# A change to a kernel

A Trainium2 kernel in raw Bass. Each change is traced through the code before it is run; then its result is given, and at the end why.

## The inputs

From the reference program:

~~~python
D_MODEL = 2048
BATCH = 1
SEQ = 256
DEPTH = 1
HEAD_DIM = 128
A_HEADS = 12
DILATED_PATTERNS = ((128, 1), (512, 4), (2048, 16))
B_HEADS = 8
M_HEADS = 4
M_HEAD_DIM = 256
MEM_LEN = 256
A_WIDTH = A_HEADS * HEAD_DIM
B_WIDTH = B_HEADS * HEAD_DIM
M_WIDTH = M_HEADS * M_HEAD_DIM
N_BRANCH = 3
BLK = 128
REL_BUCKETS = 32
REL_MAX_DIST = 2048
EPS = 1e-6
IN_WIDTHS = (A_WIDTH, A_WIDTH, A_WIDTH, A_WIDTH,
             B_WIDTH, B_WIDTH, B_WIDTH, B_WIDTH, B_HEADS,
             M_WIDTH, M_WIDTH, N_BRANCH * D_MODEL)
IN_COLS = 4 * A_WIDTH + 4 * B_WIDTH + B_HEADS + 2 * M_WIDTH + N_BRANCH * D_MODEL
kernel_name = "hybrid_gated_dilated_fox_memory_block"
_drawn_inputs = setup_inputs
def setup_inputs(seed: int = 0) -> dict:
    key = jax.random.key(seed)
    ks = jax.random.split(key, 20)
    f32 = jnp.float32
    def gain(k, shape):
        return 1.0 + 0.02 * jax.random.normal(k, shape, f32)
    return {
        "x": jax.random.normal(ks[0], (BATCH, SEQ, D_MODEL), f32),
        "mem": jax.random.normal(ks[1], (BATCH, MEM_LEN, D_MODEL), f32),
        "norm_g": gain(ks[2], (DEPTH, D_MODEL)),
        "mem_norm_g": gain(ks[3], (DEPTH, D_MODEL)),
        "w_in": jax.random.normal(ks[4], (DEPTH, D_MODEL, IN_COLS), f32) * D_MODEL ** -0.5,
        "b_forget": jnp.linspace(2.0, 6.0, B_HEADS, dtype=f32)[None]
                    + 0.1 * jax.random.normal(ks[5], (DEPTH, B_HEADS), f32),
        "b_gate": 0.02 * jax.random.normal(ks[6], (DEPTH, N_BRANCH, D_MODEL), f32),
        "rel_bias": 0.1 * jax.random.normal(ks[7], (REL_BUCKETS, A_HEADS), f32),
        "q_norm_a": gain(ks[8], (DEPTH, HEAD_DIM)),
        "k_norm_a": gain(ks[9], (DEPTH, HEAD_DIM)),
        "q_norm_b": gain(ks[10], (DEPTH, HEAD_DIM)),
        "k_norm_b": gain(ks[11], (DEPTH, HEAD_DIM)),
        "q_norm_m": gain(ks[12], (DEPTH, M_HEAD_DIM)),
        "k_norm_m": gain(ks[13], (DEPTH, M_HEAD_DIM)),
        "w_mem_kv": jax.random.normal(ks[14], (DEPTH, D_MODEL, 2 * M_WIDTH), f32) * D_MODEL ** -0.5,
        "w_proj_a": jax.random.normal(ks[15], (DEPTH, A_WIDTH, D_MODEL), f32) * A_WIDTH ** -0.5,
        "w_proj_b": jax.random.normal(ks[16], (DEPTH, B_WIDTH, D_MODEL), f32) * B_WIDTH ** -0.5,
        "w_proj_m": jax.random.normal(ks[17], (DEPTH, M_WIDTH, D_MODEL), f32) * M_WIDTH ** -0.5,
        "w_out": jax.random.normal(ks[18], (DEPTH, D_MODEL, D_MODEL), f32) * D_MODEL ** -0.5,
    }
def setup_inputs(seed=0):
    import zlib
    import numpy as np
    out = dict(_drawn_inputs(seed))
    spreads = {}
    factors = {'norm_g': 8.0,
     'mem_norm_g': 8.0,
     'b_gate': 8.0,
     'rel_bias': 8.0,
     'q_norm_a': 8.0,
     'k_norm_a': 8.0,
     'q_norm_b': 8.0,
     'k_norm_b': 8.0,
     'q_norm_m': 8.0,
     'k_norm_m': 8.0}
    for name, (base, spread) in spreads.items():
        noise = np.random.default_rng([zlib.crc32(name.encode()), seed]).standard_normal(out[name].shape)
        drawn = base * np.exp(spread * noise) if base else spread * noise
        out[name] = __import__('jax').numpy.asarray(drawn.astype(out[name].dtype))
    for name, factor in factors.items():
        out[name] = (out[name] * factor).astype(out[name].dtype)
    return out
~~~

## The kernel

This version passes the check below. Parts that the changes do not touch are left out, as marked.

~~~python
import math
import numpy as np
import concourse.bass as bass
from concourse import mybir
from concourse.alu_op_type import AluOpType as ALU
F32 = mybir.dt.float32
F32R = mybir.dt.float32r
ACT = mybir.ActivationFunctionType
AX = mybir.AxisListType
P = 128
D = 2048
S = 256
TT = S // P
KT = D // P
CW = 512
# ... lines 16 to 27 left out
UK = 2
RING = 4
CU = KT // UK
BODY_U = 4 * CU
PROJ_K = (MW // P, AW // P, BW // P)
MERGE_U = 3 * CU + sum(PROJ_K) // UK
M_GROUPS = MW // CW
A_GROUPS = AW // CW
B_GROUPS = BW // CW
AB_GROUPS = A_GROUPS + B_GROUPS
GROUPS = M_GROUPS + AB_GROUPS
LAST_M = M_GROUPS
NCH = D // CW
OZ_M, OZ_A, OZ_B = 0, PROJ_K[0], PROJ_K[0] + PROJ_K[1]
SEG = 3 * P
S_SCORES = 1
S_PV = 14
U_Z = (2, 3)
U_LOGITS = (3, 5)
U_PROBS = (4, 6)
U_OZ = (17, 18)
U_SQ = (10, 18)
U_NORM = (13, 21)
U_TURN = (15, 23)
U_SCALE = 22
U_BIAS = 28
U_CROW = (27, 28)
U_FORGET = (30, 31)
L_TURN = (11, 15)
U_PROBT = 9
U_PCOPY = 14
L_PROBT = 8
L_OZT = 13
L_MERGEDT = 10
U_OZT = 19
U_QSPLIT, U_KSPLIT, U_VSPLIT, U_PSPLIT = 24, 29, 30, 15
M_LATER = 3
U_SPLIT = (26, 27)
U_MERGEDT = 24
# ... lines 67 to 73 stand in the diff
U_MEM_SQ = (11, 12)
U_LAST_MIX, U_LAST_TURN, L_LAST_TURN, U_LAST_SPLIT = (1, 2), 3, 5, (9, 10)
OUT_RUNS = ((0, 0, 12), (1, 0, 12), (0, 12, KT), (1, 12, KT), (2, 0, KT), (3, 0, KT))
OUT_UNITS = [(n, k) for n, k0, k1 in OUT_RUNS for k in range(k0, k1, UK)]
OUT_END = [max(s for s, (m, _) in enumerate(OUT_UNITS) if m == n) + 1 for n in range(D // CW)]
U_RESULT = ((15, 15), (18, 19), (26, 27))
U_STORE = (18, 21, 29)
U_V = (27, 28)
U_GATHER = (14, 17)
U_GATHER_LATER = ((8, 11), (13, 16))
S_BLOCKS = 4
# ... lines 85 to 92 stand in the diff
                PAIR_LOADS.append(("s", 0, 2 * at))
            PAIR_UNITS.append(("s", at, q, len(PAIR_LOADS) - 1))
        else:
            k = PAIR_C + UK * sum(u[0] == "c" and u[1] == at for u in PAIR_UNITS)
            if k % LK == 0:
                PAIR_LOADS.append(("c", at, k))
            PAIR_UNITS.append(("c", at, k, PAIR_LOADS.index(("c", at, k // LK * LK))))
PAIR_LEN = len(PAIR_UNITS)
PAIR_S_END = max(i for i, u in enumerate(PAIR_UNITS) if u[0] == "s") + 1
PAIR_U = PAIR_LEN + CU + sum(PROJ_K) // UK
LOADS = MERGE_U // 2
def pair_load(s):
    return PAIR_UNITS[s][3] if s < PAIR_LEN else len(PAIR_LOADS) + (s - PAIR_LEN) // 2
PAIR_END = [max(s for s in range(PAIR_U) if pair_load(s) == i) for i in range(LOADS)]
def merge_start(m0, n):
    return m0 if fixed(n, 0) else m0 + n * PAIR_U - (PAIR_U - MERGE_U)
def last_use(slot, n):
    return max(x for x in range(n) if x % RING == slot)
def fixed(n, value):
    return isinstance(n, int) and n == value
def hybrid_block(nc, x, mem, norm_g, mem_norm_g, w_in, b_forget, b_gate, rel_bias,
                 q_norm_a, k_norm_a, q_norm_b, k_norm_b, q_norm_m, k_norm_m,
                 w_mem_kv, w_proj_a, w_proj_b, w_proj_m, w_out, consts, onehot, out):
    def sb(name, shape, dt=F32):
        return nc.alloc_sbuf_tensor(name, shape, dt)
    hT = [sb("hT_hi", [P, KT, S], F32R), sb("hT_lo", [P, KT, S], F32R)]
    mT = [sb("mT_hi", [P, KT, S], F32R), sb("mT_lo", [P, KT, S], F32R)]
    ozT = [sb("ozT_hi", [P, sum(PROJ_K), S], F32R), sb("ozT_lo", [P, sum(PROJ_K), S], F32R)]
    raw = sb("w_raw", [P, RING, LK, CW])
    whi = sb("w_hi", [P, RING, UK, CW], F32R)
    wlo = sb("w_lo", [P, RING, UK, CW], F32R)
    group = sb("group", [P, 8 * 1024])
    def part(at, n):
        return group[:, at:at + n]
    qT = part(0, 1024).rearrange("p (t b s) -> p t b s", t=TT, b=4)
    kT = part(1024, 1024).rearrange("p (i t b s) -> p t b i s", i=4, t=TT, b=4)
# ... lines 129 to 142 left out
    gx_rows = part(0, P)[0:KT]
    x_sb = part(2 * D, 2 * D).rearrange("p (t d) -> p t d", t=TT)
    split_q, split_k, split_v, split_p = ([o[:, at:at + 4].rearrange("p k s -> p (k s)") for o in ozT]
                                          for at in (12, 16, 20, 24))
# ... lines 147 to 151 left out
    mem_landed = [part(at, 1024) for at in (2048, 3072, 5120, 3072)]
# ... lines 153 to 155 left out
    gates = [part(at, 1024).rearrange("p (t c) -> p t c", t=TT) for at in (4096, 1024, 2048)]
# ... lines 157 to 170 left out
    vec_rows = sb("vec_rows", [8 + KT, P])
# ... lines 172 to 174 left out
    wf = sb("wf", [P, KT, B_HEADS])
    wf_both = ozT[0][:, 0, 0:KT * 2 * B_HEADS].rearrange("p (k h) -> p k h", k=KT)
# ... lines 177 to 181 left out
    gx = sb("gx", [P, KT])
    gm = sb("gm", [P, KT])
# ... lines 184 to 202 left out
                 for k, n in prob_blocks.items()}
    means_dram = nc.dram_tensor("mem_means", (4, TT, 32), F32, kind="Internal").ap()
    mem_dram = [nc.dram_tensor(f"turned_mem_{c}", (P, 4, 256), F32, kind="Internal").ap() for c in range(4)]
    acc = [[nc.alloc_psum_tensor(f"acc{c}{t}", [P, CW], F32) for t in range(TT)] for c in range(2)]
    side = [nc.alloc_psum_tensor(f"side{i}", [P, CW], F32) for i in range(4)]
    x_banks = side + acc[1] + side[0:2]
    p1, p3, p5, p7 = side
    p2, p4, p6, c22 = acc[0][0], acc[0][1], acc[1][0], acc[1][1]
    def x_bank(k):
        return (acc[1][0] if k == 1 else x_banks[k // 2])[:, k % 2 * S:k % 2 * S + S]
    sem = nc.alloc_semaphore
    load_in = [sem(f"load_in{i}") for i in range(RING)]
    x_in = [sem(f"x_in{i}") for i in range(len(U_X))]
    first_tile_in, first_half_in = [sem(f"first_tile_in{i}") for i in range(UK)], sem("first_half_in")
    g_in, vec_in, rel_in, mem_in = sem("g_in"), sem("vec_in"), sem("rel_in"), [sem(f"mem_in{i}") for i in range(2)]
    ident_in, cst_in = sem("ident_in"), sem("cst_in")
    bf_in, wf_in = sem("bf_in"), sem("wf_in")
    hi_done, lo_done, unit_used = sem("hi_done"), sem("lo_done"), sem("unit_used")
    tail_done = sem("tail_done")
    chunk_taken = sem("chunk_taken")
    scores_done, logits_done, probs_done = sem("scores_done"), sem("logits_done"), sem("probs_done")
    probT_copied, pv_done = sem("probT_copied"), sem("pv_done")
    mq_hi, mq_lo, mk_hi, mk_lo = sem("mq_hi"), sem("mq_lo"), sem("mk_hi"), sem("mk_lo")
    mv_hi, mv_lo, mp_hi, mp_lo = sem("mv_hi"), sem("mv_lo"), sem("mp_hi"), sem("mp_lo")
    inv_done, rden_done, oz_done = sem("inv_done"), sem("rden_done"), sem("oz_done")
    oz_turned, oz_out, oz_in = sem("oz_turned"), sem("oz_out"), sem("oz_in")
    oz_hi, oz_lo = sem("oz_hi"), sem("oz_lo")
    m_turned, m_out, m_in = sem("m_turned"), sem("m_out"), sem("m_in")
    squares, sums, means, roots = sem("squares"), sem("sums"), sem("means"), sem("roots")
    turned, turn_out = sem("turned"), sem("turn_out")
    prob_turned, prob_out, prob_in = sem("prob_turned"), sem("prob_out"), sem("prob_in")
    qT_in, kT_in, q_scaled = sem("qT_in"), sem("kT_in"), sem("q_scaled")
    z_tanh, gains_set = sem("z_tanh"), sem("gains_set")
    bias_in, bias_out, forget_out = sem("bias_in"), sem("bias_out"), sem("forget_out")
    gb_in, gate_tanh = sem("gb_in"), sem("gate_tanh")
    mixed, m_hi, m_lo = sem("mixed"), sem("m_hi"), sem("m_lo")
    res_in, out_sem = sem("res_in"), sem("out_sem")
    t13_done, t2_done, t4_done = sem("t13_done"), sem("t2_done"), sem("t4_done")
    p1_copied, folded, token_sum = sem("p1_copied"), sem("folded"), sem("token_sum")
    pair_in = [sem(f"pair_in{i}") for i in range(2)]
    ts_hi, ts_lo = sem("ts_hi"), sem("ts_lo")
    pre = {n: sem("pre_" + n) for n in (
        "half rel gains gxT gx gm sumx0 sumx1 sumx meanx rootx halfx xT x_hi x_lo wf_hi wf_lo dvec dvec_sb dvec_out w_hi w_lo "
        "summ meanm means_out means_in rootm mem_turned mem_out mem_back0 mem_back1 mem_back2 mem_back3 mT_hi mT_lo "
        "fbT fbT_sb fb vb v0 v1 vneg e u ln log1p lf ccol ccol_sb crow_sb crow_out crow_in0 crow_in1 fbias").split()}
    x_v = x.rearrange("b (t p) d -> (b p) t d", p=P)
    mem_v = mem.rearrange("b (t p) d -> (b p) t d", p=P)
    out_v = out.rearrange("b (t p) d -> (b p) t d", p=P)
    x_c = x.rearrange("b (t p) d -> (b p) t d", p=P)
    w_in_v = w_in.rearrange("l (k p) n -> (l p) k n", p=P)
    w_kv_v = w_mem_kv.rearrange("l (k p) n -> (l p) k n", p=P)
    w_pa = w_proj_a.rearrange("l (k p) n -> (l p) k n", p=P)
    w_pb = w_proj_b.rearrange("l (k p) n -> (l p) k n", p=P)
    w_pm = w_proj_m.rearrange("l (k p) n -> (l p) k n", p=P)
    w_o = w_out.rearrange("l (k p) n -> (l p) k n", p=P)
    def body_chunks(kind, b):
        if kind == "m":
            return [(w_in_v[:, :, M0:], b * CW), (w_kv_v, b * CW), (w_kv_v[:, :, MW:], b * CW),
                    (w_in_v[:, :, M0 + MW:], b * CW)]
        if kind == "a":
            return [(w_in_v[:, :, i * AW:], b * CW) for i in range(4)]
        return [(w_in_v[:, :, B0 + i * BW - A_GROUPS * CW:], b * CW) for i in range(4)]
    gate_pair = w_in_v[:, :, G0:G0 + 2 * D].rearrange("p k (g c) -> p k g c", g=2)
    def x_cols(b):
        return slice(X_COLS[b], X_COLS[b + 1])
    block = nc.Block()
    with block as block:
        @block.sync
        def _(sp):
            sp.dma_start(ident, consts[:, 0:P]).then_inc(ident_in, 16)
            sp.dma_start(gx_rows, norm_g.rearrange("l (k p) -> (l k) p", p=P)).then_inc(g_in, 16)
            def load(view, col, k, slot):
                sp.dma_start(raw[:, slot], view[:, k:k + LK, bass.ds(col, CW)]).then_inc(load_in[slot], 16)
            def mem_half(i):
                cols = slice(i * D // 2, (i + 1) * D // 2)
                sp.dma_start(mem_sb[:, :, cols], mem_v[:, :, cols]).then_inc(mem_in[i], 16)
            def sp_x(b):
                sp.dma_start(x_sb[:, :, x_cols(b)], x_v[:, :, x_cols(b)]).then_inc(x_in[b], 16)
            def loads(chunks, u0, before, beside=None):
                i = 0
                for view, col, tiles in chunks:
                    for k in range(0, tiles, LK):
                        slot = i % RING
                        if i >= RING:
                            sp.wait_ge(lo_done, u0 + 2 * (i - RING) + 2)
                        elif before is not None:
                            sp.wait_ge(lo_done, u0 + 2 * (last_use(slot, before) - before) + 2)
                        if before is None and i == 0:
                            sp.dma_start(raw[:, 0, 1], view[:, 1, bass.ds(col, CW)]).then_inc(first_tile_in[1], 16)
                            sp_x(1)
                            sp.dma_start(raw[:, 0, UK:], view[:, UK:LK, bass.ds(col, CW)]).then_inc(load_in[0], 16)
                            sp_x(2)
                        elif before is None and i == 1:
                            sp.dma_start(raw[:, 1, 0:UK], view[:, k:k + UK, bass.ds(col, CW)])\
                              .then_inc(first_half_in, 16)
                            sp.dma_start(raw[:, 1, UK:], view[:, k + UK:k + LK, bass.ds(col, CW)])\
# ... lines 299 to 301 left out
                        else:
                            load(view, col, k, slot)
                        if before is None and i == 3:
                            sp.wait_ge(pre["gx"], 1)
                            mem_half(0)
                        if before is None and i == 5:
                            mem_half(1)
                            sp.dma_start(cst[:, P:], consts[:, P:]).then_inc(cst_in, 16)
                        if beside is not None:
# ... lines 311 to 363 left out
            def body(kind, g, b, u0, before):
# ... lines 365 to 387 left out
                    if not fixed(g, 0):
                        oz_turn(g - 1, i)
                loads([(w, c, KT) for w, c in body_chunks(kind, b)], u0, before, beside)
            body("a", 0, 0, 0, None)
            for b in range(M_GROUPS):
                body("m", b + 1, b, (b + 1) * BODY_U, 2 * CU)
            ab0 = M_GROUPS * BODY_U
            for b in range(1, A_GROUPS):
                body("a", b + M_GROUPS, b, ab0 + b * BODY_U, 2 * CU)
            with sp.Fori(A_GROUPS, AB_GROUPS) as b:
                body("b", b + M_GROUPS, b, ab0 + b * BODY_U, 2 * CU)
            def merge_first(u0):
                views = [(w_in_v[:, :, G0 + i * D:], KT) for i in (2, 0, 1)]
                views += [(w_pm, PROJ_K[0]), (w_pa, PROJ_K[1]), (w_pb, PROJ_K[2])]
                def beside(i):
                    prob_turn("last", GROUPS - 1, i)
                    oz_turn(GROUPS - 1, i)
                loads([(w, 0, tiles) for w, tiles in views], u0, 2 * CU, beside)
            def merge(n, u0):
                c = (n - 1) * CW
                rest = [(w_in_v[:, :, G0 + 2 * D:], KT), (w_pm, PROJ_K[0]), (w_pa, PROJ_K[1]), (w_pb, PROJ_K[2])]
                rest = [(w, k) for w, tiles in rest for k in range(0, tiles, LK)]
                for i in range(LOADS):
                    slot = i % RING
                    if i >= RING:
                        sp.wait_ge(lo_done, u0 + PAIR_END[i - RING] + 1)
                    else:
                        sp.wait_ge(lo_done, u0 + 2 * (last_use(slot, LOADS) - LOADS) + 2)
                    if i >= len(PAIR_LOADS):
                        w, k = rest[i - len(PAIR_LOADS)]
                        load(w[:, :, CW:], c, k, slot)
                    else:
                        kind, gate, k = PAIR_LOADS[i]
                        if kind == "c":
                            load(gate_pair[:, :, gate, CW:], c, k, slot)
                        else:
                            sp.dma_start(raw[:, slot, 0::2], gate_pair[:, k:k + 2, 0, CW:][:, :, bass.ds(c, CW)])\
                                .then_inc(load_in[slot], 16)
                            sp.dma_start(raw[:, slot, 1::2], gate_pair[:, k:k + 2, 1, CW:][:, :, bass.ds(c, CW)])\
                                .then_inc(pair_in[slot // 2], 16)
                    merged_turn(n - 1, i)
            m0 = GROUPS * BODY_U
            merge_first(m0)
            with sp.Fori(1, NCH) as n:
                merge(n, merge_start(m0, n))
            def last_turn(i):
                if i == L_LAST_TURN:
                    sp.wait_ge(m_turned, NCH)
                    spread(turn_dram[2], last_squares, m_out)
                if i == L_LAST_TURN + 1:
                    sp.wait_ge(m_out, 64 * NCH)
                    gather(part(3 * 1024, 1024), turn_dram[2], m_in)
            loads([(w_o[:, k0:k1], n * CW, k1 - k0) for n, k0, k1 in OUT_RUNS], merge_start(m0, NCH), LOADS,
                  last_turn)
        @block.gpsimd
        def _(pool):
            pool.memset(half[:], -0.5).then_inc(pre["half"], 1)
            pool.wait_ge(pre["half"], 1)
            pool.memset(rel[32:33, :], 1.0).then_inc(pre["rel"], 1)
            pool.wait_ge(pre["xT"], 6)
            pool.dma_start(rel[0:32, :], rel_bias).then_inc(rel_in, 16)
            pool.dma_start(oh[:], onehot).then_inc(rel_in, 16)
            for i, (g, n) in enumerate(((q_norm_a, 1), (k_norm_a, 1), (q_norm_b, 1), (k_norm_b, 1),
                                        (q_norm_m, 2), (k_norm_m, 2))):
                row = i if n == 1 else 4 + 2 * (i - 4)
                pool.dma_start(vec_rows[row:row + n], g.rearrange("l (h p) -> (l h) p", p=P)).then_inc(vec_in, 16)
            pool.dma_start(vec_rows[8:], mem_norm_g.rearrange("l (k p) -> (l k) p", p=P)).then_inc(vec_in, 16)
            pool.dma_start(bf[:], b_forget.to_broadcast([P, B_HEADS])).then_inc(bf_in, 16)
            pool.wait_ge(pre["rel"], 1)
            pool.wait_ge(pre["meanx"], 1)
            pool.tensor_tensor(rsx[:, 0:2], msx[:, 0:2], half[:, 0:2], ALU.pow).then_inc(pre["rootx"], 1)
            for i in range(2 * M_GROUPS + 2):
                pool.wait_ge(means, i + 1)
                n = 8 if i < 2 else 4
                pool.tensor_tensor(rs[:, 0:n], ms[:, 0:n], half[:, 0:n], ALU.pow).then_inc(roots, 1)
                if i == 1:
                    pool.wait_ge(pre["meanm"], 1)
                    pool.wait_ge(pre["rootx"], 1)
                    with nc.allow_non_contiguous_dma(reason="256 words, once"):
# ... lines 467 to 478 left out
        def _(act):
            def hi(u0, s, lc, before=BODY_U):
                ld = s // 2
                slot = ld % RING
                if fixed(u0, 0) and s == 0:
                    for j in range(UK):
                        token_hi(j)
                        act.wait_ge(first_tile_in[j], 16)
                        act.activation(whi[:, 0, j], raw[:, 0, j], ACT.Copy)\
# ... lines 488 to 491 left out
                else:
                    act.wait_ge(load_in[slot], 16 * lc[slot] + 16 * (ld // RING + 1))
                if s >= RING:
                    act.wait_ge(unit_used, u0 + s - RING + 1)
                elif not fixed(u0, 0):
                    act.wait_ge(unit_used, u0 + last_use(s, before) - before + 1)
                act.activation(whi[:, s % RING], raw[:, slot, UK * (s % 2):UK * (s % 2) + UK], ACT.Copy)\
# ... lines 499 to 573 left out
            def square(kind, w, c, norm, t):
                act.wait_ge(unit_used, CU * c + CU)
# ... lines 576 to 583 left out
            def z_post(g, t):
                act.wait_ge(unit_used, BODY_U * g + BODY_U)
# ... lines 586 to 662 left out
            def body(kind, g, b, lc, attn):
                u0 = g * BODY_U
                for s in range(BODY_U):
                    if attn is None and 0 < s < CU:
# ... lines 667 to 669 left out
                    if attn is None:
# ... lines 671 to 702 left out
            per = 2 * CU // RING
# ... lines 704 to 712 left out
            merge_l = [len(range(s, LOADS, RING)) for s in range(RING)]
            def merged_split(n, t, u0=None):
                act.wait_ge(m_in, 16 * n + 16)
                if u0 is None:
                    act.wait_ge(unit_used, (LAST_M + 1) * BODY_U)
                else:
                    act.wait_ge(unit_used, u0 + PAIR_S_END)
                dst = mT[0][:, bass.ds(4 * n, 4), t * P:(t + 1) * P].rearrange("p b (i s) -> p b i s", i=4)
                act.activation(dst, oz_landed[:, t], ACT.Copy).then_inc(m_hi, 1)
            def gate_bias(n, col):
                for i, src in enumerate((2, 0, 1)):
                    act.dma_start(gate_b[:, i], b_gate[0, src:src + 1, col].to_broadcast([P, CW])).then_inc(gb_in, 16)
            def gate_tanhs(n, order, i, t):
                act.wait_ge(chunk_taken, 2 * (4 * GROUPS + 6 * n) + 2 * order + t + 1)
                act.activation(gates[i][:, t], gates[i][:, t], ACT.Tanh, scale=0.5).then_inc(gate_tanh, 1)
            def merge_first(attn):
                for s in range(MERGE_U):
                    hi(m0, s, base)
                    if s in U_Z:
                        z_post(attn[1], U_Z.index(s))
                    attention(*attn, s)
                    if s == 7:
                        act.wait_ge(logits_done, 2 * GROUPS)
                        gate_bias(0, slice(0, CW))
                    for i in range(3):
                        for t in range(TT):
                            if s == 8 * i + 11 + t:
                                gate_tanhs(0, i, i, t)
                    if s - 4 in U_TOKEN_SUMS:
                        h = U_TOKEN_SUMS.index(s - 4)
                        act.wait_ge(token_sum, 6 * h + 6)
                        act.activation(token_sums[0][:, h].rearrange("p b k s -> p (b k s)"), part(0, 1024), ACT.Copy)\
                            .then_inc(ts_hi, 1)
            def hi_pair(u0, n, s, lc):
                ld = pair_load(s)
                slot = ld % RING
                act.wait_ge(load_in[slot], 16 * lc[slot] + 16 * (ld // RING + 1))
                if s >= RING:
                    act.wait_ge(unit_used, u0 + s - RING + 1)
                else:
                    act.wait_ge(unit_used, u0 + last_use(s, PAIR_U) - PAIR_U + 1)
                if s < PAIR_LEN and PAIR_UNITS[s][0] == "s":
                    kind, j, q, ld = PAIR_UNITS[s]
                    act.wait_ge(pair_in[slot // 2], 32 * (n - 1) + 16 * (j // 2) + 16)
                    if q == 0:
                        act.activation(whi[:, s % RING, 0], raw[:, slot, 0], ACT.Copy).then_inc(hi_done, 1)
                        return
                    if q == 2:
                        act.wait_ge(t13_done, S_BLOCKS * (n - 1) + j + 1)
                    if q == 3:
                        act.wait_ge(t4_done, S_BLOCKS * (n - 1) + j + 1)
                    first = 0 if q == 2 else 2
                else:
                    first = UK * (s % 2) if s >= PAIR_LEN else PAIR_UNITS[s][2] % LK
                act.activation(whi[:, s % RING], raw[:, slot, first:first + UK], ACT.Copy).then_inc(hi_done, 1)
            def merge(n):
                lc = [base[s] + n * merge_l[s] for s in range(RING)]
                u0 = merge_start(m0, n)
                for s in range(PAIR_U):
                    hi_pair(u0, n, s, lc)
                    if s in U_MERGED_SPLIT:
                        merged_split(n - 1, U_MERGED_SPLIT.index(s), u0)
                    if s == 7:
                        act.wait_ge(chunk_taken, 2 * (4 * GROUPS + 6 * n))
                        gate_bias(n, bass.ds(n * CW, CW))
                    if s == U_FOLD[0]:
                        act.wait_ge(unit_used, u0 + PAIR_S_END)
                        act.wait_ge(chunk_taken, 2 * (4 * GROUPS + 6 * n))
                        act.activation(fold[0], p1[:], ACT.Copy).then_inc(p1_copied, 1)
                    for t in range(TT):
                        if s == U_FOLD[2] + 1 + t:
                            gate_tanhs(n, 0, 1, t)
                        if s == U_FOLD[5 + t] + 2:
                            gate_tanhs(n, 1, 2, t)
                        if s == PAIR_LEN + CU + 3 + t:
                            gate_tanhs(n, 2, 0, t)
            merge_first(("ab", GROUPS - 1, OZ_A + 4 * (AB_GROUPS - 1)))
            with act.Fori(1, NCH) as n:
                merge(n)
            lc = [base[s] + NCH * merge_l[s] for s in range(RING)]
            u0 = merge_start(m0, NCH)
            act.wait_ge(chunk_taken, 2 * (4 * GROUPS + 6 * NCH - 1))
# ... lines 795 to 809 left out
        def _(dve):
            def lo(u0, s):
                if fixed(u0, 0) and s == 0:
                    for j in range(UK):
                        token_lo(j)
                        dve.wait_ge(*((hi_done, 1) if j else (pre["w_hi"], 1)))
                        dve.tensor_tensor(wlo[:, 0, j], raw[:, 0, j], whi[:, 0, j].bitcast(F32), ALU.subtract)\
# ... lines 817 to 819 left out
                dve.tensor_tensor(wlo[:, s % RING], raw[:, (s // 2) % RING, UK * (s % 2):UK * (s % 2) + UK],
                                  whi[:, s % RING].bitcast(F32), ALU.subtract).then_inc(lo_done, 1)
# ... lines 822 to 998 left out
            def beside_first(s):
# ... lines 1000 to 1009 left out
                if s == U_GAINS:
                    dve.wait_ge(pre["dvec"], 1)
                    dve.tensor_copy(gains[:], side[2][:, SEG:SEG + 8])
                    dve.tensor_copy(gm[:], side[2][:, SEG + 8:SEG + 8 + KT]).then_inc(pre["gm"], 1)
# ... lines 1014 to 1085 left out
            def body(kind, g, attn, b=None):
                u0 = g * BODY_U
                for s in range(BODY_U):
                    if attn is None and 0 < s < CU:
# ... lines 1090 to 1097 left out
                    if attn is None:
# ... lines 1099 to 1118 left out
                    if s in U_V:
                        t = U_V.index(s)
                        dve.wait_ge(unit_used, u0 + 3 * CU)
                        if attn is not None:
# ... lines 1123 to 1129 left out
            dve.tensor_copy(gx[:], acc[0][1][:, 0:KT]).then_inc(pre["gx"], 1)
# ... lines 1131 to 1138 left out
            def mix_last(n, t, c):
                dve.wait_ge(unit_used, merge_start(m0, n + 1))
# ... lines 1141 to 1155 left out
            def gate_in(n, i, t, bank, signal=chunk_taken):
                dve.wait_ge(gb_in, 48 * n + 48)
                dve.scalar_tensor_tensor(gates[i][:, t], bank[:], rsx[:, t:t + 1], gate_b[:, i], ALU.mult, ALU.add)\
                    .then_inc(signal, 1)
            def mix_m(n, t, done):
                dve.wait_ge(unit_used, done)
# ... lines 1162 to 1168 left out
            def mix_a(n, t, done, c):
                dve.wait_ge(unit_used, done)
# ... lines 1171 to 1197 left out
            def merge_first(attn):
                u0, c = m0, c0
                for s in range(MERGE_U):
# ... lines 1201 to 1205 left out
                    for i in range(3):
                        for t in range(TT):
                            if s == 8 * i + 10 + t:
                                dve.wait_ge(unit_used, u0 + (i + 1) * CU)
# ... lines 1210 to 1215 left out
                    if s in (30, 31):
                        mix_m(0, s - 30, u0 + 3 * CU + PROJ_K[0] // UK)
                    if s in (36, 37):
                        mix_a(0, s - 36, u0 + MERGE_U - PROJ_K[2] // UK, c)
            def lo_pair(u0, n, s):
                ld = pair_load(s)
                r = raw[:, ld % RING]
                if s < PAIR_LEN and PAIR_UNITS[s][0] == "s":
                    kind, j, q, ld = PAIR_UNITS[s]
                    if q == 0:
                        dve.wait_ge(hi_done, u0 + s + 1)
                        dve.tensor_tensor(wlo[:, s % RING, 0], r[:, 0], whi[:, s % RING, 0].bitcast(F32), ALU.subtract)\
                            .then_inc(lo_done, 1)
                        return
                    if q == 2:
                        done = S_BLOCKS * (n - 1) + j + 1
                        dve.wait_ge(lo_done, u0 + s)
                        dve.tensor_tensor(r[:, 0:2], r[:, 1::2], r[:, 0:2], ALU.subtract).then_inc(t13_done, 1)
                        dve.wait_ge(t13_done, done)
                        dve.tensor_tensor(r[:, 3], r[:, 3], r[:, 0], ALU.subtract).then_inc(t2_done, 1)
                        dve.wait_ge(t2_done, done)
                        dve.tensor_tensor(r[:, 2], r[:, 2], r[:, 3], ALU.subtract).then_inc(t4_done, 1)
                    first = 0 if q == 2 else 2
                else:
                    first = UK * (s % 2) if s >= PAIR_LEN else PAIR_UNITS[s][2] % LK
                dve.wait_ge(hi_done, u0 + s + 1)
                dve.tensor_tensor(wlo[:, s % RING], r[:, first:first + UK], whi[:, s % RING].bitcast(F32), ALU.subtract)\
                    .then_inc(lo_done, 1)
            def fold_products(u0, n, s):
                f0 = 8 * (n - 1)
                if s == U_FOLD[0]:
                    dve.wait_ge(unit_used, u0 + PAIR_S_END)
                    dve.wait_ge(p1_copied, n)
                    gate_in(n, 1, 0, p1, folded)
                    dve.tensor_tensor(fold[0], p6[:], fold[0], ALU.add).then_inc(folded, 1)
                if s == U_FOLD[1]:
                    dve.wait_ge(folded, f0 + 2)
                    dve.tensor_tensor(fold[1], p7[:], fold[0], ALU.add).then_inc(folded, 1)
                    dve.wait_ge(folded, f0 + 3)
# ... lines 1255 to 1260 stand in the diff
                                                 ALU.mult, ALU.add).then_inc(chunk_taken, 1)
                if s == U_FOLD[3]:
                    dve.tensor_tensor(fold[0], p5[:], fold[0], ALU.add).then_inc(folded, 1)
                    dve.wait_ge(folded, f0 + 5)
                    dve.scalar_tensor_tensor(gates[2][:, 0], fold[0], rsx[:, 0:1], gate_b[:, 2], ALU.mult, ALU.add)\
                        .then_inc(folded, 1)
                if s == U_FOLD[4]:
                    dve.tensor_tensor(fold[1], p5[:], fold[1], ALU.add).then_inc(folded, 1)
                    dve.wait_ge(folded, f0 + 7)
                    dve.scalar_tensor_tensor(gates[2][:, 1], fold[1], rsx[:, 1:2], gate_b[:, 2], ALU.mult, ALU.add)\
                        .then_inc(folded, 1)
                for t, bank in enumerate((p3, c22)):
                    if s == U_FOLD[5 + t]:
                        dve.wait_ge(unit_used, u0 + PAIR_LEN)
                        dve.wait_ge(folded, f0 + (8 if t else 6))
                        dve.scalar_tensor_tensor(gates[2][:, t], bank[:], rsx[:, t:t + 1], gates[2][:, t],
                                                 ALU.mult, ALU.add).then_inc(chunk_taken, 1)
            def merge(n):
                u0, c = merge_start(m0, n), c0 + 6 * n
                for s in range(PAIR_U):
                    lo_pair(u0, n, s)
                    if s in U_MIX:
                        mix_last(n - 1, U_MIX.index(s), c - 1)
                    if s == U_MERGEDT:
                        turn_merged(n - 1, oz_squares)
                    if s in U_MERGED_SPLIT:
                        merged_split(n - 1, U_MERGED_SPLIT.index(s))
                    fold_products(u0, n, s)
                    for t in range(TT):
                        if s == PAIR_LEN + CU + 2 + t:
                            dve.wait_ge(unit_used, u0 + PAIR_LEN + CU)
                            gate_in(n, 0, t, acc[0][t])
                        if s == PAIR_U - 8 + t:
                            mix_m(n, t, u0 + PAIR_LEN + CU + PROJ_K[0] // UK)
                        if s == PAIR_U - 2 + t:
                            mix_a(n, t, u0 + PAIR_U - PROJ_K[2] // UK, c)
# ... lines 1297 to 1301 left out
            def result(n, t):
                if n < NCH - 1:
                    dve.wait_ge(unit_used, u0 + OUT_END[n])
# ... lines 1305 to 1309 left out
            for s in range(NCH * CU):
# ... lines 1311 to 1317 left out
                for n, at in enumerate(U_RESULT):
                    for t in range(TT):
                        if s == at[t]:
# ... lines 1321 to 1324 left out
        def _(pe):
            def passes(s, x_pair, k, j, t, banks, first, last):
                tok = slice(t * P, (t + 1) * P)
                hi, lo = x_pair[0][:, k + j, tok], x_pair[1][:, k + j, tok]
                pe.matmul(banks[t][:], hi, whi[:, s % RING, j], start=first and j == 0, stop=False)
                pe.matmul(banks[t][:], hi, wlo[:, s % RING, j], start=False, stop=False)
                return pe.matmul(banks[t][:], lo, whi[:, s % RING, j], start=False, stop=last and j == UK - 1)
            def unit(u0, s, x_pair, k, banks, first, last):
                in_first = isinstance(u0, int) and u0 + s < CU
                if isinstance(u0, int) and u0 + s == 0:
                    for j in range(UK):
# ... lines 1336 to 1339 left out
                    o.then_inc(unit_used, 1)
                    return
                places = [(j, t) for j in range(UK) for t in range(TT)]
                toks = [slice(t * P, (t + 1) * P) for t in range(TT)]
                pe.wait_ge(hi_done, u0 + s + 1)
                for j, t in places:
                    if in_first and t == 0:
                        pe.wait_ge(pre["x_hi"], k + j + 1)
                    pe.matmul(banks[t][:], x_pair[0][:, k + j, toks[t]], whi[:, s % RING, j],
                              start=first and j == 0, stop=False)
                pe.wait_ge(lo_done, u0 + s + 1)
                for j, t in places:
                    pe.matmul(banks[t][:], x_pair[0][:, k + j, toks[t]], wlo[:, s % RING, j], start=False, stop=False)
                for j, t in places:
                    if in_first and t == 0:
                        pe.wait_ge(pre["x_lo"], k + j + 1)
                    o = pe.matmul(banks[t][:], x_pair[1][:, k + j, toks[t]], whi[:, s % RING, j], start=False,
                                  stop=last and j == UK - 1)
                o.then_inc(unit_used, 1)
# ... lines 1359 to 1386 left out
            def pv(kind, a, step):
                pe.wait_ge(probT_copied, 2 * a + step + 1)
                pe.wait_ge(chunk_taken, 8 * a + 6)
                bank = side[step]
                if kind == "m":
                    pe.wait_ge(mp_lo, a)
                    pe.wait_ge(mv_lo, a)
                    p2 = [p.rearrange("p (h t c) -> p h t c", h=2, t=TT) for p in split_p]
                    v2 = [v.rearrange("p (t c) -> p t c", t=TT) for v in split_v]
                    for t in range(TT):
                        for k in range(TT):
                            for n, (x, y) in enumerate(((0, 0), (0, 1), (1, 0))):
                                o = pe.matmul(bank[:, t * MD:(t + 1) * MD], p2[x][:, step, t, k * P:(k + 1) * P],
                                              v2[y][:, k, step * MD:(step + 1) * MD], start=k + n == 0,
                                              stop=k * n == 2)
                else:
                    for j in range(2):
                        h = 2 * step + j
                        cols = slice(h * HD, (h + 1) * HD)
                        pe.matmul(bank[:, j * S + P:(j + 1) * S], probs[:, h, 0:P], v_sb[:, 0, cols],
                                  start=True, stop=False)
                        pe.matmul(bank[:, j * S + P:(j + 1) * S], probs[:, h, P:2 * P], v_sb[:, 1, cols],
                                  start=False, stop=True)
                        o = pe.matmul(bank[:, j * S:j * S + P], probs[:, h, 2 * P:], v_sb[:, 0, cols],
# ... lines 1411 to 1435 left out
            pe.transpose(acc[0][1][:, 0:KT], gx_rows, ident[0:KT, 0:KT]).then_inc(pre["gxT"], 1)
# ... lines 1437 to 1440 left out
            def beside_first(s):
# ... lines 1442 to 1444 left out
                if s == 15:
                    pe.wait_ge(pre["x_lo"], KT)
                    pe.wait_ge(pre["wf_lo"], 1)
                    for k in range(KT):
                        pe.matmul(side[0][0:2 * B_HEADS, 0:S], wf_both[:, k], hT[0][:, k], start=k == 0, stop=False,
                                  skip_group_check=True)
                        o = pe.matmul(side[0][0:B_HEADS, 0:S], wf_hi[:, k], hT[1][:, k], start=False,
                                      stop=k == KT - 1, skip_group_check=True)
                    o.then_inc(pre["fbT"], 1)
                if s == 9:
                    pe.wait_ge(pre["x_lo"], KT)
# ... lines 1456 to 1458 left out
                    pe.transpose(side[2][:, SEG:SEG + 8 + KT], vec_rows[:], ident[0:8 + KT, 0:8 + KT])
# ... lines 1460 to 1477 left out
            def body(kind, g, attn):
                u0 = g * BODY_U
                for s in range(BODY_U):
                    w = s // CU
                    if attn is None:
# ... lines 1483 to 1485 left out
                    if s % CU == 0 and (attn is not None or w >= 2):
# ... lines 1487 to 1492 left out
                    unit(u0, s, x_pair, UK * (s % CU), acc[w % 2], s % CU == 0, s % CU == CU - 1)
            body("ab", 0, None)
            body("m", 1, ("ab", 0, OZ_A))
            body("m", 2, ("m", 1, OZ_M))
            body("ab", 3, ("m", 2, OZ_M + 4))
            with pe.Fori(2, AB_GROUPS) as b:
                body("ab", b + M_GROUPS, ("ab", b + M_GROUPS - 1, OZ_A + 4 * (b - 1)))
            m0 = GROUPS * BODY_U
            c0 = 4 * GROUPS
            def projections(u0, s, c, ready):
                for w, (k0, tiles, last) in enumerate(((OZ_M, PROJ_K[0], LAST_M + 1), (OZ_A, PROJ_K[1], M_GROUPS + A_GROUPS),
                                                       (OZ_B, PROJ_K[2], GROUPS))):
                    chunk_free(c + 3 + w)
                    for k in range(0, tiles, UK):
                        if ready and k == 0:
                            pe.wait_ge(oz_lo, 2 * last)
                        unit(u0, s, ozT, k0 + k, acc[(3 + w) % 2], k == 0, k == tiles - UK)
                        s += 1
            def merge_first(attn):
                u0, c = m0, c0
                for s in range(3 * CU):
                    if s % CU == 0:
                        chunk_free(c + s // CU)
                    attention(*attn, s)
                    unit(u0, s, hT, UK * (s % CU), acc[s // CU % 2], s % CU == 0, s % CU == CU - 1)
                projections(u0, 3 * CU, c, True)
            def block_unit(u0, s, j, q):
                slot = s % RING
                b2, b4, b3, b1 = ([x[:, j // 2, b, j % 2] for x in token_sums] for b in range(4))
                a11, a12, a22 = ([x[:, 2 * j + kk, t * P:(t + 1) * P] for x in hT] for t, kk in ((0, 0), (0, 1), (1, 1)))
                work = (((a11, p1),), ((a12, p2), (b4, p3)), ((b1, p5), (b3, p7)), ((a22, p4), (b2, p6)))[q]
                pe.wait_ge(hi_done, u0 + s + 1)
                for i, (a, bank) in enumerate(work):
                    pe.matmul(bank[:], a[0], whi[:, slot, i], start=j == 0, stop=False)
                pe.wait_ge(lo_done, u0 + s + 1)
# ... lines 1528 to 1534 stand in the diff
                banks = ((p2, p4), (p3, c22))[chunk]
                first = chunk == 1 and k == PAIR_C
                places = [(j, t) for j in range(UK) for t in range(TT)]
                toks = [slice(t * P, (t + 1) * P) for t in range(TT)]
                pe.wait_ge(hi_done, u0 + s + 1)
                for j, t in places:
                    pe.matmul(banks[t][:], hT[0][:, k + j, toks[t]], whi[:, slot, j],
                              start=first and j == 0 and t == 1, stop=False)
                pe.wait_ge(lo_done, u0 + s + 1)
                for j, t in places:
# ... lines 1545 to 1551 stand in the diff
                pe.wait_ge(ts_lo, 2)
                chunk_free(c)
                for s, (kind, at, k, ld) in enumerate(PAIR_UNITS):
                    if s == 3:
                        chunk_free(c + 1)
                    if kind == "s":
                        block_unit(u0, s, at, k)
                    else:
                        chunk_unit(u0, s, at, k)
                chunk_free(c + 2)
                for k in range(0, KT, UK):
                    unit(u0, PAIR_LEN + k // UK, hT, k, acc[0], k == 0, k == KT - UK)
                projections(u0, PAIR_LEN + CU, c, False)
            merge_first(("ab", GROUPS - 1, OZ_A + 4 * (AB_GROUPS - 1)))
            with pe.Fori(1, NCH) as n:
                merge(n)
            u0, c = merge_start(m0, NCH), c0 + 6 * NCH
            for s, (n, k) in enumerate(OUT_UNITS):
                if k == 0:
                    chunk_free(c + n)
                if (n, k) == (0, 12):
                    pe.wait_ge(m_lo, 2 * NCH)
                if s < NCH * CU - 1:
                    unit(u0, s, mT, k, acc[n % 2], k == 0, k == KT - UK)
                    continue
                pe.wait_ge(lo_done, u0 + s + 1)
                for t in range(TT):
                    for j in range(UK):
                        o = passes(s, mT, k, j, t, acc[n % 2], False, True)
                    o.then_inc(tail_done, 1)
_INS = ["x", "mem", "norm_g", "mem_norm_g", "w_in", "b_forget", "b_gate", "rel_bias", "q_norm_a", "k_norm_a",
        "q_norm_b", "k_norm_b", "q_norm_m", "k_norm_m", "w_mem_kv", "w_proj_a", "w_proj_b", "w_proj_m", "w_out"]
def shape_constants():
    p, c = np.arange(P)[:, None], np.arange(2 * P)[None, :]
    causal = np.where(c - P > p, MASKED, 0.0)
    consts = np.concatenate([np.eye(P), (c >= p) * 1.0, causal], axis=1).astype(np.float32)
# ... lines 1588 to 1617 left out
~~~

## The check

Each version is built for the chip and then run in the instruction-level simulator with its race detector on. The run must end, and the outputs must be finite and agree with the reference within bounds. A version can fail by a data race, a semaphore race, a deadlock, NaN or inf, wrong values, a read of memory that it has not written, or a refusal by the build. The simulator fills memory that was never written with NaN and refuses most reads of bytes that still belong to an earlier tile. The race detector takes semaphore waits and drains, with what follows from them, as order. Queue order serves between TensorE's matmuls and transposes, except in the row-tile case below; on another engine it does not order a compute instruction's write after an earlier compute instruction's read, whatever the distance. It also counts as data races, when nothing orders them, two engines on one PSUM bank and 32-partition quadrant, reads included; two matmuls from different row tiles of one tiling mode into one bank and quadrant; and two Pool instructions in which different Q7 cores both read or both write the same 16 partitions, the cores being counted from each operand's start partition. A wait on an engine's compute instruction covers its earlier compute instructions. Most reads of SBUF or PSUM bytes last written under another tensor's name are refused, padding included.

## Change 1, to the kernel above

~~~diff
--- before.py
+++ after.py
@@ -67,7 +67,7 @@
 U_MERGED_SPLIT = (34, 35)
 U_MIX = (3, 4)
 U_TOKEN_SUMS = (22, 28)
-U_FOLD = (21, 22, 23, 25, 26, 27, 28)
+U_FOLD = (17, 18, 23, 19, 20, 27, 28)
 U_GAINS = 12
 U_MEM_TURN = (8, 11, 14, 17)
 U_MEM_SPLIT = (20, 21, 24, 25, 26, 27, 30, 31)
@@ -85,8 +85,7 @@
 PAIR_C = 8
 PAIR_UNITS = []
 PAIR_LOADS = []
-for kind, at, run in (("s", 0, 4), ("c", 0, 2), ("s", 1, 4), ("c", 0, 2), ("s", 2, 4), ("c", 1, 1), ("s", 3, 4),
-                      ("c", 1, 3)):
+for kind, at, run in (("s", 0, 4), ("s", 1, 4), ("s", 2, 4), ("s", 3, 4), ("c", 0, 4), ("c", 1, 4)):
     for q in range(run):
         if kind == "s":
             if q == 0:
@@ -1255,6 +1254,7 @@
                     dve.scalar_tensor_tensor(gates[1][:, 1], fold[1], rsx[:, 1:2], gate_b[:, 1], ALU.mult, ALU.add)\
                         .then_inc(folded, 1)
                 if s == U_FOLD[2]:
+                    dve.wait_ge(unit_used, u0 + PAIR_LEN - 4)
                     for t, bank in enumerate((p2, p4)):
                         dve.wait_ge(folded, f0 + (4 if t else 1))
                         dve.scalar_tensor_tensor(gates[1][:, t], bank[:], rsx[:, t:t + 1], gates[1][:, t],
@@ -1528,7 +1528,7 @@
                 for i, (a, bank) in enumerate(work):
                     pe.matmul(bank[:], a[0], wlo[:, slot, i], start=False, stop=False)
                 for i, (a, bank) in enumerate(work):
-                    o = pe.matmul(bank[:], a[1], whi[:, slot, i], start=False, stop=j == S_BLOCKS - 1 and bank is not p3)
+                    o = pe.matmul(bank[:], a[1], whi[:, slot, i], start=False, stop=j == S_BLOCKS - 1 and bank not in (p2, p3, p4))
                 o.then_inc(unit_used, 1)
             def chunk_unit(u0, s, chunk, k):
                 slot = s % RING
@@ -1545,7 +1545,7 @@
                     pe.matmul(banks[t][:], hT[0][:, k + j, toks[t]], wlo[:, slot, j], start=False, stop=False)
                 for j, t in places:
                     o = pe.matmul(banks[t][:], hT[1][:, k + j, toks[t]], whi[:, slot, j], start=False,
-                                  stop=j == UK - 1 and k == KT - UK and chunk == 1)
+                                  stop=j == UK - 1 and k == KT - UK)
                 o.then_inc(unit_used, 1)
             def merge(n):
                 u0, c = merge_start(m0, n), c0 + 6 * n
~~~

### Trace

1. Hunks, in order.
   - `U_FOLD` becomes (17, 18, 23, 19, 20, 27, 28). It times the DVE folds of banks p1 to p7 and c22, the ACT copy of p1, and the tanhs of gates 1 and 2 in `merge`.
   - The `PAIR_UNITS` order becomes s0, s1, s2, s3, c0 x4, c1 x4. This alters `PAIR_LOADS`, the `raw` slots, `pair_in`, `PAIR_END` and `PAIR_S_END`.
   - A wait `unit_used >= u0 + PAIR_LEN - 4` is added before p2 and p4 are read.
   - The `stop` flag on p2 and p4 leaves the last block unit.
   - The `stop` flag is now set on the last unit of either chunk.

2. Units: s0 at 0-3, s1 at 4-7, s2 at 8-11, s3 at 12-15, c0 at 16-19, c1 at 20-23. `PAIR_LEN` stays 24, `PAIR_S_END` goes from 21 to 16, and `PAIR_U` = 24 + 8 + 14 = 46. Loads: s0, s1, s2, s3, c0k8, c0k12, c1k8, c1k12, eight in all. `pair_load(45)` = 8 + 10 = 18, so 19 loads, equal to `LOADS` = 38 // 2.

3. Are the p2/p4 reads late enough? The last c0 unit is 19, so `unit_used` u0+20 covers it, and `PAIR_LEN - 4` is 20. DVE waits at s=23, after issuing lo 23. PE needs only lo 19 for unit 19, so there is no cycle. The new `stop` falls at k=14 of chunk 0, which is the last matmul into p2 and p4. For c1, p3 and c22 end at unit 23, and `U_FOLD[5]` waits for u0+24. Closed.

4. Do the reordered folds keep their hazards ordered? At 17, `folded` reaches f0+2. At 18, DVE waits for f0+2, then f0+3, and the `gates[1][:, 1]` write makes f0+4. At 19, `fold[0]` is overwritten; its reader was op 3, already waited for. The wait for f0+5 then also covers op 4, which read `fold[1]`. At 20, `fold[1]` is overwritten after that wait. At 23 the waits f0+1 and f0+4 hold. Counts 5 to 8 keep their meaning for `U_FOLD[5]`. Closed.

5. ACT at s=17 waits for `unit_used` u0+16, which needs hi and lo through 15 only. DVE at 17 waits for `p1_copied`, and ACT copies after hi 17, with no dependence on lo 17. The tanhs for gate 1 fall at 24 and 25, after the takes at 23. No deadlock is seen.

6. Reuse of `raw`: loads 0-3 take slots 0-3, and loads 4-7 reuse them. Load 4 waits for `lo_done` u0 + `PAIR_END[0]` + 1 = u0+4. The in-place differences of s0 precede lo of unit 2 on DVE, so they are covered. Load 5 waits for u0+8. The bytes are safe against overwriting.

7. `pair_in` is a separate matter. SP does `.then_inc(pair_in[slot // 2], 16)`, and ACT does `act.wait_ge(pair_in[slot // 2], 32 * (n - 1) + 16 * (j // 2) + 16)`. Before, the s loads sat in slots 0, 2, 0, 2: s0 and s2 on `pair_in[0]`, s1 and s3 on `pair_in[1]`. `j // 2` matched that, and the second load of each pair was held back by `lo_done`. Now the slots are 0, 1, 2, 3: s0 and s1 share `pair_in[0]`, s2 and s3 share `pair_in[1]`.

8. Trip n=1. s0 (j=0) waits for `pair_in[0] >= 16`, and s1 (j=1) waits for the same 16. Each of the two DMAs adds 16. Does anything hold the s1 DMA until s0's wait has passed? For i=1, `last_use(1, 19)` = 17, so SP waits for `lo_done` u0 - 2, the previous stage. `merged_turn(n - 1, i)` between them is not printed. At i=0, `last_use(0, 19)` = 16 gives u0 - 4. Nothing printed waits for s0's units, so both DMAs are in flight together. The Trainium skill's DMA page says that two in-flight DMAs sharing one semaphore can fill each other's count, and that completion is not FIFO per issuing engine. ACT's first wait can be met by increments of either.

9. Consequence for s1: once s0's 16 has arrived, the wait at unit 4 passes whether or not s1's odd planes landed. `load_in[1]` covers only planes 0 and 2. Unit 5 reads planes 2 and 3, and plane 3 comes from the DMA no wait covers. That is a possible data race on `raw[:, 1, 3]`.

10. s2 and s3 on `pair_in[1]` both wait for 32. s2 therefore waits for s3's DMA too. SP issues load 3 after `lo_done` u0 - 6, so this ends. In trip n=2, s0 waits for 48 with s0 and s1 able to bring it, the same fault.

11. Ranking: the shared count fails at the first wait of the first `merge` trip, unit 0, before the read of plane 3 at unit 5. The shared semaphore with two unordered increments is structural on every schedule. The unprotected read is the second face of the same fault. The forecast is a semaphore race on `pair_in[0]`, with a data race on `raw` as the nearest alternative.

Verdict before the run: it fails with a semaphore race (chance of passing: 4 in 100).

### Result

The version failed with a semaphore race.

~~~text
SemaphoreRace: Activation (I-2067) waits for semaphore $180 pair_in0 >= 16, which can be met by SP (I-654) (incremented it to 16) and also by SP (I-667) (incremented it to 32): on hardware the wait may pass after either.
~~~

## Trying a fix

Step 8 found it: `pair_in0` (>= 16, n=1) can be met by either odd-plane load, s0's or s1's, since the new order puts them in slots 0 and 1. `pair_in[1]` has the same slip. Each slot needs its own semaphore, counted once per trip.

~~~diff
--- before.py
+++ after.py
@@ -239,5 +239,5 @@
     t13_done, t2_done, t4_done = sem("t13_done"), sem("t2_done"), sem("t4_done")
     p1_copied, folded, token_sum = sem("p1_copied"), sem("folded"), sem("token_sum")
-    pair_in = [sem(f"pair_in{i}") for i in range(2)]
+    pair_in = [sem(f"pair_in{i}") for i in range(RING)]
     ts_hi, ts_lo = sem("ts_hi"), sem("ts_lo")
     pre = {n: sem("pre_" + n) for n in (
@@ -424,5 +424,5 @@
                                 .then_inc(load_in[slot], 16)
                             sp.dma_start(raw[:, slot, 1::2], gate_pair[:, k:k + 2, 1, CW:][:, :, bass.ds(c, CW)])\
-                                .then_inc(pair_in[slot // 2], 16)
+                                .then_inc(pair_in[slot], 16)
                     merged_turn(n - 1, i)
             m0 = GROUPS * BODY_U
@@ -753,5 +753,5 @@
                 if s < PAIR_LEN and PAIR_UNITS[s][0] == "s":
                     kind, j, q, ld = PAIR_UNITS[s]
-                    act.wait_ge(pair_in[slot // 2], 32 * (n - 1) + 16 * (j // 2) + 16)
+                    act.wait_ge(pair_in[slot], 16 * (n - 1) + 16)
                     if q == 0:
                         act.activation(whi[:, s % RING, 0], raw[:, slot, 0], ACT.Copy).then_inc(hi_done, 1)
~~~

Each slot now gets one odd-plane load per trip, so 16 * n counts exactly that load and those before it. The next trip's load waits for `lo_done`, which follows ACT's wait. Two more semaphores are allocated and should fit. The larger risk is the earlier folds: `gates[2]` is now written before the step `U_MERGEDT`, and the buffers that step reads are not printed. A pass is likely. Chance of passing: 77 in 100.

The patched version passed the check.

The run confirms that one semaphore per slot removes the reported race and that no second fault follows in the simulator; the patched version was not run on a chip. It cures the fault and gives up none of the change, only two more semaphores. "`pair_in[1]` has the same slip" is false: s2 and s3 wait for 32 * n, which counts both loads. The race alone therefore did not call for separate semaphores on slots 2 and 3. The forecast's worry over `gates[2]` was a guess at left-out lines.

## Why change 1 failed

A wait for a count must not be satisfiable by different sets of increments. Between DMAs, as here, an increment that the wait did not count is safe only when it is ordered after the wait or after the increments that the wait counted. The race detector applies this rule.

Before the change, blocks sharing a semaphore also shared a slot, and `sp.wait_ge(lo_done, u0 + PAIR_END[i - RING] + 1)` held the later load back.

A chip could be harmed too: s1's wait accepts s0's increment outright, leaving s1's planes 1 and 3 uncovered (not run).

The trace in hindsight. Steps 7 and 8 decided it, and both hold. Step 8 left the unprinted `merged_turn` open; the reported race agrees that it orders nothing there. The uncovered read of plane 3 in step 9 comes from the same shared count and is gone in the patched version, where s1 waits on its own `pair_in[1]`. Step 10 is right that s2 waits for s3's DMA too, which is excess order and no race. The pass agrees with steps 3 to 6 on the fold order and `stop` flags, within the simulator.

To carry over. When a reordering of loads moves them to other ring slots, recompute which DMAs share each slot-indexed semaphore. Check that each increment that a wait does not count is ordered after that wait or after the increments that it counts, and that the expected count still includes the right load.
